# A change to a kernel

A Trainium2 kernel in raw Bass. Each change is traced through the code before it is run; then its result is given, and at the end why.

## The inputs

From the reference program:

~~~python
D_MODEL = 1024
BATCH = 1
SEQ = 1024
DEPTH = 2
N_MIXERS = 3
EPS = 1e-6
D_FF = 4 * D_MODEL
MLSTM_HEADS = 4
MLSTM_DV = D_MODEL // MLSTM_HEADS
MLSTM_DQK = MLSTM_DV // 2
MLSTM_CHUNK = 128
GATE_SOFTCAP = 15.0
MLSTM_QK = MLSTM_HEADS * MLSTM_DQK
MLSTM_IN = 2 * MLSTM_QK + 2 * D_MODEL + 2 * MLSTM_HEADS
DIFF_HEADS = 8
DIFF_DH = D_MODEL // (2 * DIFF_HEADS)
DIFF_DV = 2 * DIFF_DH
Q_BLOCK = 128
ROPE_THETA = 10000.0
SSD_INNER = 2 * D_MODEL
SSD_HEADDIM = 64
SSD_HEADS = SSD_INNER // SSD_HEADDIM
SSD_GROUPS = 8
SSD_STATE = 128
SSD_CONV = 4
SSD_CHUNK = 128
SSD_BC = SSD_GROUPS * SSD_STATE
SSD_CONV_DIM = SSD_INNER + 2 * SSD_BC
SSD_IN = SSD_INNER + SSD_CONV_DIM + SSD_HEADS
kernel_name = 'hybrid_mlstm_diffattn_ssd_trunk'
~~~

The reference program's inputs, by name, type and shape:

~~~text
x: float32 [1, 1024, 1024]
ln_mix: float32 [2, 1024]
ln_mlp: float32 [2, 1024]
w_up: float32 [2, 1024, 4096]
w_down: float32 [2, 4096, 1024]
ln_f: float32 [1024]
mlstm_w_in: float32 [1, 1024, 3080]
mlstm_b_gate: float32 [1, 8]
mlstm_norm: float32 [1, 1024]
mlstm_w_out: float32 [1, 1024, 1024]
diff_w_in: float32 [1, 1024, 3072]
diff_lam: float32 [1, 4, 64]
diff_norm: float32 [1, 128]
diff_w_out: float32 [1, 1024, 1024]
ssd_w_in: float32 [0, 1024, 6176]
ssd_conv_w: float32 [0, 4, 4096]
ssd_conv_b: float32 [0, 4096]
ssd_dt_bias: float32 [0, 32]
ssd_A_log: float32 [0, 32]
ssd_D: float32 [0, 32]
ssd_norm: float32 [0, 2048]
ssd_w_out: float32 [0, 2048, 1024]
~~~

## The kernel

This version passes the check below. Parts that the changes do not touch are left out, as marked.

~~~python
import math
import concourse.bass as bass
from concourse import mybir
from contextlib import ExitStack
import numpy as np
D = 1024
S = 1024
P = 128
NT = D // P
HALF = S // 2
NB = S // P
DFF = 4 * D
# ... lines 13 to 15 left out
AH = 8
EPS = 1e-6
CAP = 15.0
NEG = -1e30
BATCHES = [-(-(m + 1) // 3) for m in range(NB)]
BEFORE = [sum(BATCHES[:m]) for m in range(NB)]
BATCH = sum(BATCHES)
RSQRT_LINKS = 9
# ... lines 24 to 34 stand in the diff
    dh = D // (2 * AH)
    inv = (np.float32(10000.0) ** (-np.arange(0, dh, 2, dtype=np.float32) / np.float32(dh))).astype(np.float32)
    ang = np.arange(S, dtype=np.float32)[None, :] * inv[:, None]
    c, s = np.cos(ang), np.sin(ang)
    return (np.concatenate([c, c, c, c], 0).astype(np.float32),
            np.concatenate([-s, s, -s, s], 0).astype(np.float32))
class Chain:
# ... lines 42 to 47 left out
    def turn(self, start, index, per):
        self.base, self.n = start + index * per, 0
    def straight(self, start):
        self.base, self.n = start, 0
class Feed:
    def __init__(self, do, total):
        self.do, self.total, self.at = do, total, 0
    def __call__(self, n):
        end = min(self.at + n, self.total)
        self.do(self.at, end)
        self.at = end
def trunk(nc, x, ln_mix, ln_mlp, w_up, w_down, ln_f, m_w_in, m_b, m_norm, m_w_out,
# ... lines 60 to 64 left out
    G_MIX = [1, 1 + 24 + 8]
    G_OUT = [g + 24 for g in G_MIX]
# ... lines 67 to 121 left out
    with ExitStack() as ctx:
        def sem(name):
            return ctx.enter_context(nc.semaphore(name))
        def sb(name, shape, dt=f32, stack=ctx):
            return stack.enter_context(nc.sbuf_tensor(name, shape, dt))
        h = sb("h", [P, NT, S])
        rstd_bc = sb("rstd_bc", [P, 2, HALF])
        acc = sb("acc", [P, 2, HALF])
# ... lines 130 to 133 left out
        ident = sb("ident", [P, P])
# ... lines 135 to 138 left out
        again = sb("again", [P, 1])
        gbias = sb("gbias", [36, 2])
        small = sb("small", [P, 12, NB])
# ... lines 142 to 162 left out
        one = ((hi_low, hi_high), (lo_low, lo_high))
# ... lines 164 to 176 left out
        with ExitStack() as s:
            a_next = sb("a_next", [P, 3, S], stack=s)
            swap = sb("swap", [P, 2, S], stack=s)
            q_hi = sb("q_hi", [P, 2, S], f32r, stack=s)
            q_lo = sb("q_lo", [P, 2, S], f32r, stack=s)
# ... lines 182 to 184 left out
            ee = sb("ee", [P, 2, S], stack=s)
            at = sb("at", [P, NB, P], stack=s)
# ... lines 187 to 218 left out
        ROW = [0, 2, 1, 3, 4]
        mgain = gains[:, 5 * NT:6 * NT]
        gain_rows = relu[0:6 * NT + 1, 1, 0:P]
        vtok = relu[:, :, :].rearrange("p a b -> p (a b)").rearrange("p (n d) -> p n d", d=P)
        o8 = sq[:, :, :].rearrange("p a b -> p (a b)").rearrange("p (n d) -> p n d", d=P)
        dps = ctx.enter_context(nc.psum_tensor("dps", [P, 2, HALF], f32))
        aps = ctx.enter_context(nc.psum_tensor("aps", [P, 4, HALF], f32))
        mps = ctx.enter_context(nc.psum_tensor("mps", [P, 2, HALF], f32))
# ... lines 227 to 241 left out
        evac = sem("evac")
# ... lines 243 to 273 left out
        swapped = [sem("q_swapped"), sem("k_swapped")]
        pool_rot, rot_ready, qk_hi, qk_ready = sem("pool_rot"), sem("rot_ready"), sem("qk_hi"), sem("qk_ready")
        q_lo_ready, q_repeated = sem("q_lo_ready"), sem("q_repeated")
        vt_done, vt_ready = sem("vt_done"), sem("vt_ready")
        s_done, max_ready, exp_done = sem("s_done"), sem("max_ready"), sem("exp_done")
        comb_ready, t_done, t_out = sem("comb_ready"), sem("t_done"), sem("t_out")
        pv_done, o_out = sem("pv_done"), sem("o_out")
        on_ready = sem("on_ready")
        oy_done, oy_out = sem("oy_done"), sem("oy_out")
# ... lines 283 to 286 left out
        def _(sp):
# ... lines 288 to 304 left out
            sp.wait_ge(const_ok, 1)
            for j in range(2):
                sp.dma_start(w_raw[:, 0, :, 32 * j:32 * j + MH],
                             m_w_in[0][:, gcol0 + MH * j:gcol0 + MH * (j + 1)]
# ... lines 309 to 314 stand in the diff
                    for p in range(6):
                        if layer == 0:
                            w = m_w
                            base, step = [(1024, 256), (1152, 256), (512, 128), (0, 128),
                                          (2048, 256), (2176, 256)][p]
                            col = base + step * i
                            if p == 3 and not first:
                                col = (step - 1) * i + sp.snap(i + 0)
# ... lines 323 to 328 stand in the diff
                                load_x(3, NT)
                                sp.wait_ge(gate_split, 1)
                            load_panel(None, slot, tiles(w, col))
                        else:
                            load_panel(g + p, slot, tiles(w, col))
                        if first and p == 1:
                            sp.wait_ge(act_ready, 32 * layer + 16)
                            sp.dma_start(hspill, h[:, :, :]).then_inc(spilled, 16)
                six(0, True)
                with sp.Fori(1, 4) as i:
                    six(i)
# ... lines 340 to 346 stand in the diff
                    else:
                        sp.wait_ge(hid_ready, HID_OUT[layer] + LATE[layer] + t - EARLY[layer] + 1)
                    sp.dma_start(h[:, t], hspill[:, t]).then_inc(reloaded[t >= EARLY[layer]], 16)
                with sp.Fori(1, 4) as i:
# ... lines 351 to 373 left out
            def mlp_loads(layer):
                if layer == 0:
                    sp.wait_ge(y_out, 4 * MH)
                else:
                    sp.wait_ge(oy_out, 2 * AH)
# ... lines 379 to 439 left out
        def _(pool):
            nc.gpsimd.memset(w_raw[:, 0], 0.0).then_inc(const_ok, 1)
            nc.gpsimd.memset(ident[:, :], 0.0).then_inc(pool_chain, 1)
# ... lines 443 to 468 left out
            for n in range(2, 2 * NT):
# ... lines 470 to 472 left out
                nc.gpsimd.tensor_tensor(acc[:, n % 2], acc[:, n % 2], sq[:, n % 2], ALU.add).then_inc(x_added, 1)
# ... lines 474 to 478 left out
            def split_early(layer):
                hi, lo = one
                pool.wait_ge(half_done, 2 * G_OUT[layer])
                for t in range(EARLY[layer]):
                    if layer == 0:
                        pool.wait_ge(y_out, 4 * (t * P // MV + 1))
                    else:
                        pool.wait_ge(oy_out, 2 * (t + 1))
# ... lines 487 to 495 left out
            def rotate(hd, j):
                x, partner = a_next[:, j], swap[:, j]
                pool.wait_ge(swapped[j], 64 * hd + 64)
# ... lines 499 to 501 left out
                nc.gpsimd.tensor_tensor(x, x, partner, ALU.add).then_inc(rot_ready, 1)
# ... lines 503 to 559 left out
        def _(pe):
            def half_panel(g, slot, half, hi, lo, ready=None, base=0, hook=None):
                if half == 0:
                    pe.wait_ge(w_split, g)
                pe.wait_ge(evac, 2 * g + half - 1)
# ... lines 565 to 575 left out
            def dense(x_in, g0, slot0, start, end):
                for u in range(start, end):
                    p, half, k = u // 16, (u // 8) % 2, u % 8
                    g, slot = g0 + p, (slot0 + p) % 2
                    if k == 0:
                        if half == 0:
                            pe.wait_ge(w_split, g)
                        pe.wait_ge(evac, 2 * g + half - 1)
                    rh, rl = (piece(t, k, half) for t in x_in)
                    nc.tensor.matmul(dps[:, half], w_hi[:, slot, k], rh, start=(k == 0), stop=False)
                    nc.tensor.matmul(dps[:, half], w_lo[:, slot, k], rh, start=False, stop=False)
                    last = nc.tensor.matmul(dps[:, half], w_hi[:, slot, k], rl, start=False, stop=(k == NT - 1))
                    if k == NT - 1:
                        last.then_inc(half_done, 1)
# ... lines 590 to 698 left out
            def early_tile(layer, s, half):
                for k in range(EARLY[layer]):
                    if EARLY_AT[layer][k] != s:
                        continue
                    if k == half == 0:
                        pe.wait_ge(w_split, G_OUT[layer])
                        pe.wait_ge(evac, 2 * G_OUT[layer])
                    pe.wait_ge(y_early, EARLY[0] * layer + k + 1)
                    out_tile(layer, half, k)
# ... lines 708 to 718 left out
            for s in range(NT + 2):
# ... lines 720 to 728 left out
                if s == 0:
                    pe.wait_ge(gain_ld, 16 * 5)
                    n_rows = 6 * NT + 1
                    nc.tensor.transpose(mps[:, 1, 0:n_rows], gain_rows,
                                        ident[0:n_rows, 0:n_rows]).then_inc(gain_done, 1)
                if s >= 2:
# ... lines 735 to 737 left out
                    for half in range(2):
                        pe.wait_ge(act_ready, 2 * d + half + 1)
                        rh, rl = (piece(v, d, half) for v in one)
# ... lines 741 to 747 left out
            half_panel(G_MIX[0], G_MIX[0] % 2, 0, *one, hook=lambda: broadcast_rstd(0))
            half_panel(G_MIX[0], G_MIX[0] % 2, 1, *one)
            def gate_transposes():
                pe.wait_ge(gate_act, 2)
                for c in range(NB):
                    last = nc.tensor.transpose(aps[:, c // 4, (c % 4) * P:(c % 4 + 1) * P],
                                               g_out[:, c * P:(c + 1) * P], ident[:, :])
                last.then_inc(gt_done, 1)
            def mlstm_core(hd, feed, early=lambda s, half: None):
                feed(8)
                pe.wait_ge(rowsel_ready, 2 * hd + 1)
                for half in range(2):
                    last = nc.tensor.matmul(aps[:, half], ones[:, :], rowsel[:, half], start=True, stop=True)
                last.then_inc(rb_done, 1)
                pe.wait_ge(rowsel_ready, 2 * hd + 2)
                for half in range(2):
                    last = nc.tensor.matmul(aps[:, 2 + half], ones[:, :], selrow[:, half * HALF:(half + 1) * HALF],
                                            start=True, stop=True)
                last.then_inc(rb_done, 1)
                feed(4)
                pe.wait_ge(nm_ready, hd + 1)
                for s in range(NB + 1):
                    if s < NB:
# ... lines 771 to 775 left out
                        nc.tensor.transpose(aps[:, b, 0:P], mk_cur[:, tok], ident[:, :])
                        for j in range(2):
                            nc.tensor.transpose(aps[:, b, (1 + j) * P:(2 + j) * P], mv_cur[:, j, tok], ident[:, :])
                        nc.tensor.matmul(aps[:, b, 3 * P:4 * P], mk_cur[:, tok], mq_cur[:, tok],
                                         start=True, stop=True).then_inc(a_done, 1)
                        feed(3)
                    if s >= 1:
                        early(s, 0)
# ... lines 784 to 789 left out
                        nc.tensor.matmul(aps[:, 2 + b, 0:MV + 1], pm[:, b], vt[:, b], start=True, stop=False)
                        nc.tensor.matmul(aps[:, 2 + b, 0:MV + 1], qs[:, b], st[:, b], start=False, stop=True)
                        nc.tensor.matmul(mps[:, 0, 0:MV + 1], kw[:, b], vt[:, b],
                                         start=True, stop=True).then_inc(n_done, 1)
                        feed(2 if s < NB else 20)
                        early(s, 1)
                for j in range(2):
                    pe.wait_ge(hy_ready, 2 * hd + j + 1)
                    for c in range(NB):
                        last = nc.tensor.transpose(aps[:, 2 * j + c // 4, (c % 4) * P:(c % 4 + 1) * P],
                                                   hn[:, c, j * P:(j + 1) * P], ident[:, :])
                last.then_inc(hy_done, 1)
            panels(G_MIX[0], G_MIX[0] % 2, 6, *one, skip=1)
            gate_transposes()
            with pe.Fori(0, MH - 1) as hd:
                feed = Feed(lambda u, v: dense(one, G_MIX[0] + 6 * (hd + 1), G_MIX[0] % 2, u, v), 6 * 16)
                mlstm_core(hd, feed)
                feed(6 * 16)
            mlstm_core(MH - 1, lambda n: None, lambda s, half: early_tile(0, s, half))
            out_product(0)
            mlp(0)
# ... lines 811 to 818 stand in the diff
                        e = max(min(w, o + HALF), o + 2 * P)
                        to = aps[:, 2 * c + o // HALF, 0:e - o]
                        nc.tensor.matmul(to, q_hi[:, c, rows_], k_st[:, c, o:e], start=True, stop=False)
# ... lines 822 to 836 stand in the diff
                last.then_inc(vt_done, 1)
# ... lines 838 to 889 stand in the diff
            def out_block(n):
                for j in range(2):
                    if n >= 3:
                        pe.wait_ge(f_out[j], n - 2)
                    for d in range(4):
                        last = nc.tensor.transpose(out_bank(n, j)[:, d * P:(d + 1) * P],
                                                   h[:, 4 * j + d, n * P:(n + 1) * P], ident[:, :])
# ... lines 897 to 907 left out
        def _(act):
# ... lines 909 to 913 left out
            def emit(e, d, half, n, ready, value):
# ... lines 915 to 921 left out
                last = nc.scalar.activation((acc if e == 0 and d == 0 else sq)[:, half], src, ACT.Square)
                if e == 0:
                    last = nc.scalar.activation(piece(one[0], d, half), src, ACT.Copy,
                                                scale=gain[:, ROW[e], d:d + 1])
                elif half == tokens(1):
                    last = nc.scalar.activation(b_ring[d // 4][:, 0, d % 4], src, ACT.Copy,
                                                scale=gain[:, ROW[e], d:d + 1])
                last.then_inc(emit_hi, 1)
            ch = Chain(act, act_chain)
            def split_y(layer):
                for half in range(2):
                    if layer == 0:
                        act.wait_ge(y_out, 4 * (MH - 1) + 2 * (half + 1))
                    else:
                        act.wait_ge(oy_out, 2 * (AH - 1) + half + 1)
                    for t in range(EARLY[layer], NT):
                        cut = slice(half * HALF, (half + 1) * HALF)
                        nc.scalar.activation(piece(one[0], t, half), h[:, t, cut], ACT.Copy).then_inc(ysplit, 1)
            def emissions(e, g):
                for d in range(NT):
                    for half in range(2):
                        emit(e, d, half, 16 * e + 2 * d + half,
                             evac, 2 * (g + d) + half + 1)
                    if d >= NT - 2:
                        a_split(e // 2, 0, d - (NT - 2))
            def a_split(layer, unit, j):
# ... lines 948 to 967 left out
                nc.scalar.activation(kt_view(A_HI[a % 3]), half_of(RAW[name], q), ACT.Copy).then_inc(a_hi, 1)
            def b_split(layer, unit, s, q):
# ... lines 970 to 975 left out
                if unit == 0:
# ... lines 977 to 979 left out
                    if s == 5:
                        for n in range(2):
                            d = 4 + 2 * q + n
                            last = nc.scalar.activation(to[:, n], h_block(2, 2, q)[:, n], ACT.Copy,
                                                        scale=gain[:, ROW[2 * layer + 1], d:d + 1])
# ... lines 985 to 1001 left out
            def minuend(layer, q):
                for n in range(2):
                    d = 2 * q + n
                    last = nc.scalar.activation(a22d[:, d], h_block(1, 2, q)[:, n], ACT.Copy,
                                                scale=gain[:, ROW[2 * layer + 1], d:d + 1])
                last.then_inc(x12_ready, 1)
            def copy_out(layer, unit, s, q):
                act.wait_ge(hs_done, half_stage(layer, unit, s, q))
                if s == 0:
                    nc.scalar.activation(tiles_of(h11, q), x_bank(q), ACT.Copy).then_inc(p1_read, 1)
                elif s == 2:
                    nc.scalar.activation(tiles_of(h22, q), z_bank(q), ACT.Copy).then_inc(p5_read, 1)
                elif s == 3:
                    nc.scalar.activation(tiles_of(h12, q), x_bank(q), ACT.Copy).then_inc(u2_read, 1)
            def square(layer, c, block, q):
# ... lines 1017 to 1021 left out
                nc.scalar.activation(t, t, ACT.Square).then_inc(h_ready, 1)
            def last_emit(layer, n):
# ... lines 1024 to 1046 left out
                nc.scalar.activation(to, h[:, d, cut], ACT.Copy,
                                     scale=gain[:, ROW[e], d:d + 1]).then_inc(emit_hi, 1)
# ... lines 1049 to 1109 left out
            def last_emits(layer, s, q):
                at = {(4, 0): (0, 2), (4, 1): (2, 4), (5, 0): (4, 6), (5, 1): (6, 8), (6, 0): (8, 10),
                      (6, 1): (10, 16)}.get((s, q), (0, 0))
                for n in range(*at):
# ... lines 1114 to 1122 left out
            ch.link(nc.scalar.activation(g_ti, g_z[0:MH], ACT.Tanh, scale=1.0 / CAP, bias=gbias[0:MH, 1:2]))
            ch.link(nc.scalar.activation(g_tf, g_z[32:32 + MH], ACT.Tanh, scale=1.0 / CAP,
                                         bias=gbias[32:32 + MH, 1:2]))
            ch.link(nc.scalar.activation(g_ex, g_tf, ACT.Exp, scale=-CAP))
            nc.scalar.activation(g_nlf, g_ex, ACT.Ln, bias=1.0)
            nc.scalar.activation(g_li, g_ti, ACT.Copy, scale=CAP).then_inc(gate_act, 1)
# ... lines 1129 to 1133 left out
            nc.scalar.activation(rows[32:32 + MH], g_astate, ACT.Exp, scale=-1.0)
            nc.scalar.activation(rows[0:MH], g_m, ACT.Copy, scale=-1.0).then_inc(gate_act, 1)
            act.wait_ge(gates_ready, 1)
            def mlstm_core(hd):
                g = G_MIX[0] + 6 * hd
                act.wait_ge(evac, 2 * (g + 6))
                nc.scalar.activation(mo[:, :, :], mo[:, :, :], ACT.Sigmoid).then_inc(sig_ready, 1)
                act.wait_ge(nm_ready, hd + 1)
                for s in range(NB + 1):
                    if s < NB:
# ... lines 1144 to 1147 left out
                        nc.scalar.activation(kw[:, b], aps[:, b, 0:P], ACT.Copy, scale=cols[:, 2, c, ds(hd, 1)])
                        nc.scalar.activation(vt[:, b, 0:MV], aps[:, b, P:3 * P], ACT.Copy).then_inc(v_ready, 1)
# ... lines 1150 to 1153 left out
                    if s >= 1:
                        c, n, b = s - 1, 8 * hd + s - 1, (s - 1) % 2
                        act.wait_ge(n_done, n + 1)
                        nc.scalar.activation(hn[:, c], aps[:, 2 + b, 0:MV + 1], ACT.Copy)
                        nc.scalar.activation(mps[:, 1, b * MV:(b + 1) * MV], aps[:, 2 + b, 0:MV], ACT.Square,
                                             accum_out=small[:, 3, c:c + 1]).then_inc(num_out, 1)
            with act.Fori(0, MH) as hd:
                mlstm_core(hd)
            split_y(0)
            emissions(1, G_OUT[0])
            mlp(0)
            act.wait_ge(hs_done, half_stage(0, UNITS - 1, 6, 1))
# ... lines 1166 to 1190 stand in the diff
                    act.wait_ge(max_ready, 2 * n + c + 1)
                    if m >= 1 and c == 0:
                        act.wait_ge(t_done, BATCH * hd + BEFORE[m])
                    nc.scalar.activation(ee[:, c, 0:w], flat(aps[:, 2 * c:2 * c + 2])[:, 0:w],
                                         ACT.Exp, bias=small[:, 7 + c, m:m + 1],
                                         accum_out=small[:, 9 + c, m:m + 1]).then_inc(exp_done, 1)
            def attention_start(hd):
                exponentials(hd, 0)
                act.wait_ge(vt_done, hd + 1)
                for j in range(2):
# ... lines 1201 to 1242 stand in the diff
            split_y(1)
            emissions(3, G_OUT[1])
            mlp(1)
            act.wait_ge(rstd_ready, 5)
            for n in range(NB):
                act.wait_ge(ft_done, 2 * n + 2)
                nc.scalar.activation(fout[:, n, HALF:D], out_bank(n, 1), ACT.Copy,
                                     scale=rstd[:, n:n + 1]).then_inc(f_out[1], 1)
        @block.vector
        def _(dve):
            ch = Chain(dve, dve_chain)
            def emit(e, d, half, n):
                cut = slice(half * HALF, (half + 1) * HALF)
                dve.wait_ge(emit_hi, n + 1)
                if e == 0:
                    nc.vector.scalar_tensor_tensor(piece(one[1], d, half), h[:, d, cut], gain[:, ROW[e], d:d + 1],
                                                   piece(one[0], d, half).bitcast(f32), ALU.mult,
                                                   ALU.subtract).then_inc(act_ready, 1)
                    return
                nc.vector.tensor_tensor(acc[:, half], acc[:, half], sq[:, half], ALU.add).then_inc(act_ready, 1)
# ... lines 1263 to 1267 left out
            def rsqrt(v, y, t):
                ch.link(nc.vector.tensor_scalar(y.bitcast(i32), v.bitcast(i32), -0.5, float(0x5F3759DF),
                                                ALU.mult, ALU.add))
                for step in range(3):
# ... lines 1272 to 1274 left out
                    if step < 2:
                        ch.link(last)
                return last
            def norm(e, sums=mps):
                dve.wait_ge(ss_done, e + 1)
                ch.link(nc.vector.tensor_scalar(small[:, 0], sums[:, 0, 0:NB], 1.0 / D, EPS, ALU.mult, ALU.add))
                rsqrt(small[:, 0], rstd[:, :], small[:, 1]).then_inc(rstd_ready, 1)
                if e in (0, 2):
                    dve.wait_ge(bc_done, e + 1)
                    nc.vector.tensor_copy(rstd_bc[:, 0], aps[:, 0])
                    ch.link(nc.vector.tensor_copy(rstd_bc[:, 1], aps[:, 1]))
            def take(g, half, dst, scale=1.0):
                dve.wait_ge(half_done, 2 * g + half + 1)
                nc.vector.scalar_tensor_tensor(dst, dps[:, half], scale, rstd_bc[:, half], ALU.mult,
                                               ALU.mult).then_inc(evac, 1)
            def add_h(g, d, half):
                cut = slice(half * HALF, (half + 1) * HALF)
                dve.wait_ge(half_done, 2 * g + half + 1)
                nc.vector.tensor_tensor(h[:, d, cut], h[:, d, cut], dps[:, half:half + 1] if
                                        isinstance(d, bass.DynSlice) else dps[:, half],
                                        ALU.add).then_inc(evac, 1)
            def split_y(layer):
                hi, lo = one
# ... lines 1298 to 1305 left out
            def out_product(layer):
                nc.vector.memset(acc[:, :, :], 0.0)
                for d in range(NT):
                    late = d >= EARLY[layer]
                    dve.wait_ge(reloaded[late], 16 * sum((LATE if late else EARLY)[:layer + 1]))
# ... lines 1311 to 1418 left out
            def mlp_rstd(layer):
                dve.wait_ge(bc_done, 2 * layer + 2)
                ch.link(nc.vector.tensor_copy(rstd_bc[:, :, :], mps[:, 0:2]))
                nc.vector.memset(acc[:, :, :], 0.0).then_inc(bc_read, 1)
# ... lines 1423 to 1531 left out
            def last_emits(layer, s, q):
                at = {(4, 0): (0, 2), (4, 1): (2, 4), (5, 0): (4, 6), (5, 1): (6, 8), (6, 0): (8, 10),
# ... lines 1534 to 1540 left out
            for s in range(NT + 1):
                if s < NT:
                    dve.wait_ge(xt_done, s + 1)
                    for half in range(2):
                        nc.vector.tensor_copy(h[:, s, half * HALF:(half + 1) * HALF],
                                              aps[:, 2 * (s % 2) + half]).then_inc(xt_copied, 1)
                if s == 0:
                    dve.wait_ge(gain_done, 1)
                    nc.vector.tensor_copy(gains[:, :], mps[:, 1, 0:6 * NT + 1]).then_inc(gain_ready, 1)
# ... lines 1550 to 1557 left out
            for half in range(2):
# ... lines 1559 to 1561 left out
                last.then_inc(evac, 1)
            dve.wait_ge(evac, 2)
# ... lines 1564 to 1618 left out
            nc.vector.memset(small[:, 0, 0:1], 0.0).then_inc(gates_ready, 1)
            def mlstm_core(hd, feed):
                dve.wait_ge(evac, 2 * (G_MIX[0] + 6 * hd + 4))
# ... lines 1622 to 1629 left out
                for half in range(2):
                    nc.vector.tensor_tensor(nm[:, half].rearrange("p (n l) -> p n l", l=P),
                                            aps[:, half].rearrange("p (n l) -> p n l", l=P),
                                            mask_sl[:, :].unsqueeze(1).broadcast_to([P, 4, P]), ALU.add)
                for half in range(2):
                    last = nc.vector.tensor_copy(sc[:, half], aps[:, 2 + half])
                last.then_inc(nm_ready, 1)
                feed(4)
                dve.wait_ge(nm_ready, hd + 1)
                for s in range(NB + 1):
                    if s < NB:
# ... lines 1641 to 1646 left out
                        nc.vector.tensor_tensor(pm[:, b], em[:, b], aps[:, b, 3 * P:4 * P],
                                                ALU.mult).then_inc(p_ready, 1)
                        feed(3)
                    if s >= 1:
                        c, n, b = s - 1, 8 * hd + s - 1, (s - 1) % 2
                        dve.wait_ge(n_done, n + 1)
                        nc.vector.scalar_tensor_tensor(st[:, 1 - b], st[:, b],
                                                       sc[:, c // 4, (c % 4 + 1) * P - 1:(c % 4 + 1) * P],
                                                       mps[:, 0, 0:MV + 1], ALU.mult,
                                                       ALU.add).then_inc(st_ready, 1)
                        feed(2 if s < NB else 6)
                dve.wait_ge(num_out, 8 * hd + 8)
                den = hn[:, :, MV]
                ch.link(nc.vector.scalar_tensor_tensor(small[:, 7], den, -1.0, den, ALU.mult, ALU.max))
                ch.link(nc.vector.tensor_tensor(small[:, 7], small[:, 7],
                                                cols[:, 1, :, ds(hd, 1)].rearrange("p a b -> p (a b)"), ALU.max))
                ch.link(nc.vector.reciprocal(small[:, 8], small[:, 7]))
                ch.link(nc.vector.tensor_tensor(small[:, 9], small[:, 8], small[:, 8], ALU.mult))
                ch.link(nc.vector.tensor_tensor(small[:, 9], small[:, 9], small[:, 3], ALU.mult))
                ch.link(nc.vector.tensor_scalar(small[:, 4], small[:, 9], 1.0 / MV, EPS, ALU.mult, ALU.add))
                ch.link(rsqrt(small[:, 4], small[:, 10], small[:, 5]))
                ch.link(nc.vector.tensor_tensor(small[:, 10], small[:, 10], small[:, 8], ALU.mult))
                for j in range(2):
                    part = hn[:, :, j * P:(j + 1) * P]
                    nc.vector.tensor_tensor(part, part, small[:, 10].unsqueeze(2).broadcast_to([P, NB, P]),
                                            ALU.mult).then_inc(hy_ready, 1)
                feed(8)
# ... lines 1674 to 1676 left out
                for half in range(2):
                    for j in range(2):
                        cut = slice(half * HALF, (half + 1) * HALF)
                        nc.vector.scalar_tensor_tensor(h[:, ds(2 * hd + j, 1), cut].rearrange("p a b -> p (a b)"),
                                                       aps[:, 2 * j + half], mgain[:, ds(2 * hd + j, 1)],
                                                       mo[:, j, cut], ALU.mult, ALU.mult).then_inc(y_out, 1)
                dve.wait_ge(y_out, 4 * hd + 4)
            PER_HEAD = 9 + RSQRT_LINKS
            dve.wait_ge(gate_act, 2)
            start = ch.base + ch.n
            with dve.Fori(0, MH - 1) as hd:
                ch.turn(start, hd, PER_HEAD)
                feed = Feed(lambda u, v: mlstm_takes(hd + 1, u, v), 6 * 16)
                mlstm_core(hd, feed)
                assert ch.n == PER_HEAD
                feed(6 * 16)
            ch.straight(start + PER_HEAD * (MH - 1))
# ... lines 1694 to 1701 left out
            def attention_takes(p0, j0, start, end):
                for u in range(start, end):
                    if u % 8 == 7:
                        p, half = u // 16, (u // 8) % 2
# ... lines 1706 to 1723 stand in the diff
                    dve.wait_ge(s_done, 2 * n + c + 1)
                    diag = aps[:, 2 * c + m // 4, (m % 4) * P:(m % 4 + 1) * P]
                    ch.link(nc.vector.tensor_tensor(diag, diag, mask_qk[:, :], ALU.add))
                    nc.vector.tensor_reduce(small[:, 7 + c, m:m + 1], flat(aps[:, 2 * c:2 * c + 2])[:, 0:w],
                                            AX.X, ALU.max, negate=True).then_inc(max_ready, 1)
            def combine(hd, m):
                n, w = 8 * hd + m, P * (m + 1)
                dve.wait_ge(exp_done, 2 * n + 2)
                nc.vector.reciprocal(small[:, 11, m:m + 1], small[:, 9, m:m + 1])
                ch.link(nc.vector.reciprocal(small[:, 0, m:m + 1], small[:, 10, m:m + 1]))
                ch.link(nc.vector.tensor_scalar(small[:, 1, m:m + 1], small[:, 0, m:m + 1],
# ... lines 1735 to 1780 stand in the diff
            norm(4)
            dve.wait_ge(rstd_ready, 5)
            for n in range(NB):
                dve.wait_ge(ft_done, 2 * n + 1)
# ... lines 1785 to 1801 left out
~~~

## The check

Each version is built for the chip and then run in the instruction-level simulator with its race detector on. The run must end, and the outputs must be finite and agree with the reference within bounds. A version can fail by a data race, a semaphore race, a deadlock, NaN or inf, wrong values, a read of memory that it has not written, or a refusal by the build. The simulator fills memory that was never written with NaN and refuses most reads of bytes that still belong to an earlier tile.

## Change 1, to the kernel above

~~~diff
--- before.py
+++ after.py
@@ -24,11 +24,11 @@
 FEED_AT = [(2, 0, 0), (2, 3, 2), (2, 2, 2), (1, 2, 2), (1, 2, 2), (0, 2, 1), (1, 2, 1), (1, 2, 1),
            (1, 3, 4)]
 FEED = 3 * 16
-FEED_LAST_AT = [(3, 0, 0), (2, 2, 2), (1, 2, 1), (1, 1, 1), (1, 1, 0), (0, 1, 0), (1, 1, 0), (1, 1, 0),
+FEED_LAST_AT = [(2, 0, 0), (2, 3, 2), (1, 2, 1), (1, 1, 1), (1, 1, 0), (0, 1, 0), (1, 1, 0), (1, 1, 0),
                 (1, 3, 3)]
+STARTED = sum(FEED_AT[0]) + sum(FEED_AT[1])
 FEED_LAST = 2 * 16
 assert sum(map(sum, FEED_AT[:NB])) < 40
-SWAP_AT = [1, 3]
 MAP = [slice(0, 64), slice(64, 128)]
 LAM_INIT = 0.8 - 0.6 * math.exp(-0.3 * 1)
 def rope_constants():
@@ -309,6 +309,26 @@
                              .rearrange("(t p) n -> p t n", p=P)).then_inc(gate_ld, 16)
             load_x(1, 3)
             m_w, a_w = m_w_in[0], a_w_in[0]
+            def swap_halves(hd, j):
+                sp.wait_ge(evac, 2 * (G_MIX[1] + 3 * hd + j + 1))
+                for q, r in enumerate([32, 0, 96, 64]):
+                    sp.dma_start(swap[32 * q:32 * q + 32, j], a_next[r:r + 32, j]).then_inc(swapped[j], 16)
+            def repeat_q(hd):
+                sp.wait_ge(qk_hi, 4 * hd + 2)
+                for c in range(2):
+                    sp.dma_start(q_hi[MAP[1 - c], c].bitcast(f32), q_hi[MAP[c], c].bitcast(f32)).then_inc(q_repeated, 16)
+                sp.wait_ge(q_lo_ready, hd + 1)
+                for c in range(2):
+                    sp.dma_start(q_lo[MAP[1 - c], c].bitcast(f32), q_lo[MAP[c], c].bitcast(f32)).then_inc(q_repeated, 16)
+            def staged(i, p):
+                if p % 3 == 1:
+                    if p == 1:
+                        repeat_q(2 * i - 2)
+                    else:
+                        repeat_q(2 * i - 1)
+                    swap_halves(2 * i - 1 + p // 3, 0)
+                elif p % 3 == 2:
+                    swap_halves(2 * i - 1 + p // 3, 1)
             def mixer_loads(layer):
                 def six(i, first=False):
                     g = G_MIX[layer] + 6 * i
@@ -323,6 +343,10 @@
                         else:
                             w = a_w
                             col = (p % 3) * D + (2 * i + p // 3) * P
+                            if not first:
+                                staged(i, p)
+                            elif p >= 4:
+                                swap_halves(0, p - 4)
                         slot = (G_MIX[layer] + p) % 2
                         if first and layer == 0 and p < 2:
                             if p == 1:
@@ -340,7 +364,13 @@
                 w = (m_w_out if layer == 0 else a_w_out)[0]
                 for p in range(2):
                     g = G_OUT[layer] + p
+                    if layer == 1 and p == 1:
+                        repeat_q(AH - 2)
+                        swap_halves(AH - 1, 0)
                     load_panel(g, g % 2, tiles(w, p * P))
+                if layer == 1:
+                    swap_halves(AH - 1, 1)
+                    repeat_q(AH - 1)
                 for t in range(NT):
                     if t < EARLY[layer]:
                         sp.wait_ge(y_early, EARLY[0] * layer + t + 1)
@@ -811,8 +841,10 @@
             def scores(hd, m, first=False):
                 n = 8 * hd + m
                 w = max(P * (m + 1), 2 * P)
+                if m == 4 and not first:
+                    pe.wait_ge(oy_out, 2 * hd)
                 for c in range(2):
-                    if not first:
+                    if m > 0 or not first:
                         pe.wait_ge(exp_done, 2 * (n - 1) + c + 1)
                     rows_ = slice(m * P, (m + 1) * P)
                     for o in range(0, w, HALF):
@@ -822,15 +854,13 @@
                         last = nc.tensor.matmul(to, q_lo[:, c, rows_], k_st[:, c, o:e],
                                                 start=False, stop=True)
                     last.then_inc(s_done, 1)
-            def attention_start(hd, feed, first=False):
+            def attention_start(hd, first=False):
                 pe.wait_ge(q_repeated, 64 * hd + 64)
                 pe.wait_ge(qk_ready, hd + 1)
                 scores(hd, 0, first)
-                feed(FEED)
+                pe.wait_ge(evac, 2 * (G_MIX[1] + 3 * hd + 3))
                 if not first:
-                    attention_end(hd - 1)
-                    pe.wait_ge(oy_out, 2 * hd)
-                pe.wait_ge(evac, 2 * (G_MIX[1] + 3 * hd + 3))
+                    pe.wait_ge(o_out, 8 * hd)
                 for n in range(NB):
                     last = nc.tensor.transpose(mps[:, n // 4, (n % 4) * P:(n % 4 + 1) * P],
                                                a_next[:, 2, n * P:(n + 1) * P], ident[:, :])
@@ -838,52 +868,68 @@
             def attention_end(hd):
                 pe.wait_ge(on_ready, hd + 1)
                 for n in range(NB):
-                    last = nc.tensor.transpose(mps[:, n // 4, (n % 4) * P:(n % 4 + 1) * P],
+                    last = nc.tensor.transpose(aps[:, 1 + 2 * (n // 4), (n % 4) * P:(n % 4 + 1) * P],
                                                o8[:, n], ident[:, :])
                 last.then_inc(oy_done, 1)
-            def attention_core(hd, feed, early, plan=FEED_AT):
-                feed(plan[0][0])
-                for s in range(1, NB + 1):
+            def values(hd, m, feed, between):
+                n = 8 * hd + m
+                pe.wait_ge(comb_ready, n + 1)
+                if m == 0:
+                    pe.wait_ge(vt_ready, hd + 1)
+                else:
+                    pe.wait_ge(o_out, n)
+                for t in range(BATCHES[m]):
+                    u = BEFORE[m] + t
+                    if u >= 2:
+                        pe.wait_ge(t_out, BATCH * hd + u - 1)
+                    for j in range(3 * t, min(3 * t + 3, m + 1)):
+                        last = nc.tensor.transpose(mps[:, u % 2, (j % 3) * P:(j % 3 + 1) * P],
+                                                   ee[:, 0, j * P:(j + 1) * P], ident[:, :])
+                    last.then_inc(t_done, 1)
+                feed(between)
+                pe.wait_ge(t_out, BATCH * hd + BEFORE[m] + BATCHES[m])
+                for j in range(m + 1):
+                    last = nc.tensor.matmul(mps[:, 0, 3 * P:4 * P], at[:, j],
+                                            vtok[:, j], start=(j == 0), stop=(j == m))
+                last.then_inc(pv_done, 1)
+            def attention_first(hd, feed, first=False):
+                feed(FEED_AT[0][0])
+                scores(hd, 1, first)
+                feed(FEED_AT[1][0])
+                if not first:
+                    attention_end(hd - 1)
+                values(hd, 0, feed, FEED_AT[1][1])
+                feed(FEED_AT[1][2])
+            def attention_rest(hd, feed, early, plan=FEED_AT, first=False):
+                for s in range(2, NB + 1):
                     if s < NB:
-                        scores(hd, s)
+                        scores(hd, s, first)
                     feed(plan[s][0])
                     early(s, 0)
-                    m, n = s - 1, 8 * hd + s - 1
-                    pe.wait_ge(comb_ready, n + 1)
-                    if m == 0:
-                        pe.wait_ge(vt_ready, hd + 1)
-                    else:
-                        pe.wait_ge(o_out, n)
-                    for t in range(BATCHES[m]):
-                        u = BEFORE[m] + t
-                        if u >= 2:
-                            pe.wait_ge(t_out, BATCH * hd + u - 1)
-                        for j in range(3 * t, min(3 * t + 3, m + 1)):
-                            last = nc.tensor.transpose(mps[:, u % 2, (j % 3) * P:(j % 3 + 1) * P],
-                                                       ee[:, 0, j * P:(j + 1) * P], ident[:, :])
-                        last.then_inc(t_done, 1)
-                    feed(plan[s][1])
-                    pe.wait_ge(t_out, BATCH * hd + BEFORE[m] + BATCHES[m])
-                    for j in range(m + 1):
-                        last = nc.tensor.matmul(mps[:, 0, 3 * P:4 * P], at[:, j],
-                                                vtok[:, j], start=(j == 0), stop=(j == m))
-                    last.then_inc(pv_done, 1)
+                    values(hd, s - 1, feed, plan[s][1])
                     feed(plan[s][2])
                     early(s, 1)
             pe.wait_ge(p2_read, read_at(0, UNITS - 1, 0))
             first_panel(G_MIX[1], 2)
             panels(G_MIX[1], G_MIX[1] % 2, 4, *one, skip=1)
-            def one_head(i, a, total=FEED, plan=FEED_AT):
+            def head_feed(i, a, total=FEED):
                 g = G_MIX[1] + 3 * (a + 1) + 1
-                feed = Feed(lambda u, v: dense(one, g + 6 * i, g % 2, u, v), total)
-                attention_core(2 * i + a, feed, lambda s, half: None, plan)
-                attention_start(2 * i + a + 1, feed)
-            attention_start(0, lambda n: None, first=True)
+                return Feed(lambda u, v: dense(one, g + 6 * i, g % 2, u, v), total)
+            def one_head(i, a, total=FEED, plan=FEED_AT, last=False):
+                hd = 2 * i + a
+                feed = head_feed(i, a, total)
+                feed.at = STARTED
+                attention_rest(hd, feed, lambda s, half: None, plan)
+                attention_start(hd + 1)
+                feed(FEED)
+                attention_first(hd + 1, (lambda n: None) if last else head_feed(i, a + 1))
+            attention_start(0, first=True)
+            attention_first(0, head_feed(0, 0), first=True)
             with pe.Fori(0, AH // 2 - 1) as i:
                 for a in range(2):
                     one_head(i, a)
-            one_head(AH // 2 - 1, 0, FEED_LAST, FEED_LAST_AT)
-            attention_core(AH - 1, lambda n: None, lambda s, half: early_tile(1, s, half))
+            one_head(AH // 2 - 1, 0, FEED_LAST, FEED_LAST_AT, last=True)
+            attention_rest(AH - 1, lambda n: None, lambda s, half: early_tile(1, s, half))
             attention_end(AH - 1)
             out_product(1)
             mlp(1)
@@ -1166,25 +1212,14 @@
             act.wait_ge(act_ready, 16 * 3)
             act.dma_start(cosb[:, :], cos_t).then_inc(cs_ld, 16)
             act.dma_start(sinb[:, :], sin_t).then_inc(cs_ld, 16)
-            def swap_halves(hd, j):
-                act.wait_ge(evac, 2 * (G_MIX[1] + 3 * hd + j + 1))
-                for q, r in enumerate([32, 0, 96, 64]):
-                    act.dma_start(swap[32 * q:32 * q + 32, j], a_next[r:r + 32, j]).then_inc(swapped[j], 16)
-            def split_q(hd):
-                act.wait_ge(rot_ready, 2 * hd + 1)
-                for c in range(2):
-                    nc.scalar.activation(q_hi[MAP[c], c], a_next[MAP[c], 0], ACT.Copy).then_inc(qk_hi, 1)
+            def split_q(hd, c):
+                if c == 0:
+                    act.wait_ge(rot_ready, 2 * hd + 1)
+                nc.scalar.activation(q_hi[MAP[c], c], a_next[MAP[c], 0], ACT.Copy).then_inc(qk_hi, 1)
             def split_k(hd):
                 act.wait_ge(rot_ready, 2 * hd + 2)
                 for c in range(2):
                     nc.scalar.activation(k_st[MAP[c], c], a_next[MAP[c], 1], ACT.Copy).then_inc(qk_hi, 1)
-            def repeat_q(hd):
-                act.wait_ge(qk_hi, 4 * hd + 2)
-                for c in range(2):
-                    act.dma_start(q_hi[MAP[1 - c], c].bitcast(f32), q_hi[MAP[c], c].bitcast(f32)).then_inc(q_repeated, 16)
-                act.wait_ge(q_lo_ready, hd + 1)
-                for c in range(2):
-                    act.dma_start(q_lo[MAP[1 - c], c].bitcast(f32), q_lo[MAP[c], c].bitcast(f32)).then_inc(q_repeated, 16)
             def exponentials(hd, m):
                 n, w = 8 * hd + m, P * (m + 1)
                 for c in range(2):
@@ -1201,42 +1236,44 @@
                     last = nc.scalar.activation(vtok[:, 4 * j:4 * j + 4],
                                                 mps[:, j].rearrange("p (n d) -> p n d", d=P), ACT.Copy)
                 last.then_inc(vt_ready, 1)
+            def step(hd, s, more=False, follows=True):
+                m, n = s - 1, 8 * hd + s - 1
+                for t in range(BATCHES[m]):
+                    u = BEFORE[m] + t
+                    k = min(3, m + 1 - 3 * t)
+                    act.wait_ge(t_done, BATCH * hd + u + 1)
+                    if m >= 1 and t == 0:
+                        act.wait_ge(pv_done, n)
+                    nc.scalar.activation(at[:, 3 * t:3 * t + k],
+                                         mps[:, u % 2, 0:k * P].rearrange("p (n d) -> p n d", d=P),
+                                         ACT.Copy).then_inc(t_out, 1)
+                if s < NB:
+                    exponentials(hd, s)
+                elif more:
+                    split_k(hd + 1)
+                if s == NB - 1 and more:
+                    split_q(hd + 1, 0)
+                act.wait_ge(pv_done, n + 1)
+                if m == 0 and follows:
+                    act.wait_ge(oy_done, hd)
+                nc.scalar.activation(o8[:, m], mps[:, 0, 3 * P:4 * P], ACT.Copy,
+                                     scale=small[:, 11, m:m + 1])
+                nc.scalar.activation(acc[:, m % 2, 0:P], mps[:, 0, 3 * P:4 * P], ACT.Square,
+                                     scale=small[:, 11, m:m + 1],
+                                     accum_out=small[:, 3, m:m + 1]).then_inc(o_out, 1)
+                if s == NB - 1 and more:
+                    split_q(hd + 1, 1)
             def attention_core(hd, more):
-                for s in range(1, NB + 1):
-                    m, n = s - 1, 8 * hd + s - 1
-                    if s == NB and more:
-                        split_q(hd + 1)
-                    for t in range(BATCHES[m]):
-                        u = BEFORE[m] + t
-                        k = min(3, m + 1 - 3 * t)
-                        act.wait_ge(t_done, BATCH * hd + u + 1)
-                        if m >= 1 and t == 0:
-                            act.wait_ge(pv_done, n)
-                        nc.scalar.activation(at[:, 3 * t:3 * t + k],
-                                             mps[:, u % 2, 0:k * P].rearrange("p (n d) -> p n d", d=P),
-                                             ACT.Copy).then_inc(t_out, 1)
-                    if s < NB:
-                        exponentials(hd, s)
-                    elif more:
-                        split_k(hd + 1)
-                        repeat_q(hd + 1)
-                    b = m % 2
-                    act.wait_ge(pv_done, n + 1)
-                    nc.scalar.activation(o8[:, m], mps[:, 0, 3 * P:4 * P], ACT.Copy,
-                                         scale=small[:, 11, m:m + 1])
-                    nc.scalar.activation(acc[:, b, 0:P], mps[:, 0, 3 * P:4 * P], ACT.Square,
-                                         scale=small[:, 11, m:m + 1],
-                                         accum_out=small[:, 3, m:m + 1]).then_inc(o_out, 1)
-                    if s in SWAP_AT and more:
-                        swap_halves(hd + 1, SWAP_AT.index(s))
+                for s in range(2, NB + 1):
+                    step(hd, s, more)
                 if more:
                     attention_start(hd + 1)
-            swap_halves(0, 0)
-            swap_halves(0, 1)
-            split_q(0)
+                    step(hd + 1, 1)
+            for c in range(2):
+                split_q(0, c)
             split_k(0)
-            repeat_q(0)
             attention_start(0)
+            step(0, 1, follows=False)
             with act.Fori(0, AH - 1) as hd:
                 attention_core(hd, True)
             attention_core(AH - 1, False)
@@ -1706,18 +1743,19 @@
                         j = (j0 + p) % 3
                         take(G_MIX[1] + p0 + p, half, a_next[:, j, half * HALF:(half + 1) * HALF],
                              64 ** -0.5 if j == 0 else 1.0)
-            def split_qk(hd):
+            def split_q(hd):
                 for c in range(2):
                     dve.wait_ge(qk_hi, 4 * hd + c + 1)
                     last = nc.vector.tensor_tensor(q_lo[MAP[c], c], a_next[MAP[c], 0],
                                                    q_hi[MAP[c], c].bitcast(f32), ALU.subtract)
                 last.then_inc(q_lo_ready, 1)
+                dve.wait_ge(q_lo_ready, hd + 1)
+            def split_k(hd):
                 for c in range(2):
                     dve.wait_ge(qk_hi, 4 * hd + c + 3)
                     last = nc.vector.tensor_tensor(k_st[MAP[1 - c], c], a_next[MAP[c], 1],
                                                    k_st[MAP[c], c].bitcast(f32), ALU.subtract)
                 last.then_inc(qk_ready, 1)
-                dve.wait_ge(q_lo_ready, hd + 1)
             def mask_and_max(hd, m):
                 n, w = 8 * hd + m, P * (m + 1)
                 for c in range(2):
@@ -1735,46 +1773,62 @@
                                                 small[:, 9, m:m + 1], lamc[:, 0:1], ALU.mult, ALU.mult))
                 nc.vector.scalar_tensor_tensor(ee[:, 0, 0:w], ee[:, 1, 0:w], small[:, 1, m:m + 1],
                                                ee[:, 0, 0:w], ALU.mult, ALU.add).then_inc(comb_ready, 1)
-            def attention_core(hd, feed, more, plan=FEED_AT):
-                feed(plan[0][0])
-                for s in range(1, NB):
-                    mask_and_max(hd, s)
-                    combine(hd, s)
-                    feed(sum(plan[s]))
-                if more:
-                    split_qk(hd + 1)
+            def head_norm(hd):
                 dve.wait_ge(o_out, 8 * hd + 8)
                 ch.link(nc.vector.tensor_scalar(small[:, 4], small[:, 3], 1.0 / (D // AH), EPS, ALU.mult,
                                                 ALU.add))
                 ch.link(rsqrt(small[:, 4], small[:, 2], small[:, 5]))
                 nc.vector.tensor_tensor(o8, o8, small[:, 2].unsqueeze(2).broadcast_to([P, NB, P]),
                                         ALU.mult).then_inc(on_ready, 1)
-                if more:
-                    mask_and_max(hd + 1, 0)
+            def head_out(hd):
                 dve.wait_ge(oy_done, hd + 1)
                 dve.wait_ge(spilled, 32)
                 for half in range(2):
                     nc.vector.tensor_scalar(flat(h[:, ds(hd, 1), half * HALF:(half + 1) * HALF]),
-                                            mps[:, half], again[:, 0:1], None, ALU.mult).then_inc(oy_out, 1)
-                if more:
-                    combine(hd + 1, 0)
-                    feed(FEED)
+                                            aps[:, 1 + 2 * half], again[:, 0:1], None, ALU.mult).then_inc(oy_out, 1)
+            def attention_first(hd, feed):
+                feed(FEED_AT[0][0])
+                mask_and_max(hd, 1)
+                combine(hd, 1)
+                feed(sum(FEED_AT[1]))
+            def attention_rest(hd, feed, plan=FEED_AT):
+                for s in range(2, NB):
+                    mask_and_max(hd, s)
+                    combine(hd, s)
+                    feed(sum(plan[s]))
+            def head_feed(hd, total=FEED):
+                return Feed(lambda u, v: attention_takes(3 * hd + 4, 1, u, v), total)
             attention_takes(0, 0, 0, 3 * 16)
-            split_qk(0)
+            split_q(0)
+            split_k(0)
             attention_takes(0, 0, 3 * 16, 4 * 16)
             mask_and_max(0, 0)
             combine(0, 0)
-            def one_head(hd, total=FEED, plan=FEED_AT):
-                attention_core(hd, Feed(lambda u, v: attention_takes(3 * hd + 4, 1, u, v), total), True, plan)
+            attention_first(0, head_feed(0))
+            def one_head(hd, total=FEED, plan=FEED_AT, last=False):
+                feed = head_feed(hd, total)
+                feed.at = STARTED
+                attention_rest(hd, feed, plan)
+                split_q(hd + 1)
+                feed(sum(plan[NB]))
+                split_k(hd + 1)
+                mask_and_max(hd + 1, 0)
+                head_norm(hd)
+                combine(hd + 1, 0)
+                feed(FEED)
+                attention_first(hd + 1, (lambda n: None) if last else head_feed(hd + 1))
+                head_out(hd)
             PER_HEAD = 2 + 4 * NB + RSQRT_LINKS
             start = ch.base + ch.n
             with dve.Fori(0, AH - 2) as hd:
                 ch.turn(start, hd, PER_HEAD)
                 one_head(hd)
-                assert ch.n == PER_HEAD
+                assert ch.n == PER_HEAD, ch.n
             ch.straight(start + PER_HEAD * (AH - 2))
-            one_head(AH - 2, FEED_LAST, FEED_LAST_AT)
-            attention_core(AH - 1, lambda n: None, False)
+            one_head(AH - 2, FEED_LAST, FEED_LAST_AT, last=True)
+            attention_rest(AH - 1, lambda n: None)
+            head_norm(AH - 1)
+            head_out(AH - 1)
             split_y(1)
             out_product(1)
             mlp(1)
~~~

### Trace

1. Hunks in order.
 - Constants: `FEED_LAST_AT` starts (2,0,0),(2,3,2); `STARTED` is new; `SWAP_AT` goes.
 - SP: gains `swap_halves`, `repeat_q` and `staged`, placed between panel loads and around the two output-panel loads. Touches swap, q_hi, q_lo, swapped, q_repeated.
 - PE: `scores` gets an oy_out wait at m == 4. `attention_start` loses its inner `feed(FEED)` and `attention_end`, and gains an o_out wait. `attention_end` moves from mps to aps banks 1 and 3. `values`, `attention_first` and `attention_rest` replace the core. `one_head` is reordered.
 - ACT: its DMAs go; `split_q` is split per c; `step` gains `wait_ge(oy_done, hd)`.
 - DVE: `split_q`, `split_k`, `head_norm` and `head_out` are separated; `head_out` reads aps 1 and 3.

2. SP sequence. six(0): p=4 does swap(0,0), p=5 does swap(0,1). i=1: p=1 does repeat(0), swap(1,0); p=2 swap(1,1); p=4 repeat(1), swap(2,0); p=5 swap(2,1). i=3 ends with repeat(5), swap(6,0), swap(6,1). The output loads then do repeat(6), swap(7,0), swap(7,1), repeat(7). Every head occurs once, so `64 * hd + 64` on both semaphores is reachable. Pool's order of splits and rotations is left out and is not guessed.

3. Can a swap overwrite `swap[:, 0]` while Pool still reads it? swap(h,0) follows repeat(h-1), which waits for `qk_hi, 4 * hd + 2`. ACT raises that after `rot_ready, 2 * hd + 1`, which rotate(h-1,0) raises. For j=1, SP waits for K(h)'s evac, and DVE takes K(h) after `split_k(h-1)`. Both are ordered.

4. q_hi for hd+1 is written in step 7, while scores(hd,7) read the old one. `split_q(hd + 1, 0)` follows `exponentials(hd, 7)`, whose `max_ready` waits come after `s_done` for both c. PE has finished reading. q_lo is written by DVE after its own mask_and_max(hd,7). The qk_hi order remains q, q, k, k.

5. PSUM banks. `attention_end(hd-1)` writes aps 1 and 3 after scores(hd,1). The previous users were scores(hd-1,7), and scores(hd,0) waited for their `exp_done`. Scores with m ≤ 3 have w ≤ 512 and stay in banks 0 and 2. At m == 4 `pe.wait_ge(oy_out, 2 * hd)` holds PE until head_out(hd-1) has read. In the Trainium skill's PSUM page different banks do not collide, so DVE and ACT on 0 and 2 beside PE on 1 and 3 are safe.

6. o8 and small[:, 3]: step(hd+1,1) overwrites column 0. `act.wait_ge(oy_done, hd)` with its own head index means attention_end of the previous head, which follows `on_ready` and hence head_norm's reads. That closes it.

7. Chain count per loop trip: six mask/combine pairs in `attention_rest`, one for m=0 and one for m=1, four links each, make 32 = 4*NB. head_norm adds 2 + RSQRT_LINKS. PER_HEAD matches.

8. Feed in an ordinary trip. The running sums of FEED_AT are 2, 9, 15, 20, 25, 28, 32, 36, 44. `STARTED` = 9 agrees with attention_first's 2 + 2 + 3 + 2. Units 0..15 are K(hd+1), 16..31 V(hd+1), 32..47 Q(hd+2). After `attention_rest` PE has issued 44 units, so V(hd+1), ending at unit 31, is complete. `attention_start(hd + 1)` then waits `evac, 2 * (G_MIX[1] + 3 * hd + 3)` with the new head: V's second half. DVE takes unit 31 in plan[6]. The wait is met. Q's half 0 (unit 39) is taken after DVE's split_q(hd+1), which waited for ACT's read of a_next[:, 0].

9. The last feeding trip, hd = 6, has total FEED_LAST = 32 and FEED_LAST_AT. Sums: 2, 9, 13, 16, 18, 19, 21, 23, 30. `feed.at = STARTED` sets 9; `attention_rest` feeds s = 2..8 and ends at 30. Units 30 and 31, the last two k-steps of V7's half 1, remain.

10. Who issues those two units? In PE's `one_head` the next lines are `attention_start(hd + 1)` and only then `feed(FEED)`. Within attention_start(7), scores(7,0) go out, then comes `pe.wait_ge(evac, 2 * (G_MIX[1] + 3 * hd + 3))` = 2*(G+24). The removed code had `feed(FEED)` inside attention_start, ahead of this wait; it is now behind it.

11. Is 2*(G+24) really V7's second half? head_feed(3,0) starts at panel G + 4 + 18 = G+22, K7, so units 16..31 are panel G+23, V7. `dense` waits `evac, 2 * g + half - 1` before a half, so evac counts two per panel, and all panels through G+23 give 2*(G+24). For comparison, `swap_halves(hd, 0)` waits 2*(G+3hd+1) for Q(hd), the same convention. Without half 1 the count stays at 2*(G+24) - 1.

12. Can DVE raise it otherwise? `take` for u=31 waits `half_done, 2 * g + half + 1`, incremented only by the matmul with `k == NT - 1`, unit 31. DVE feeds 30, does split_k(7), mask(7,0), head_norm(6), combine(7,0), then `feed(FEED)` reaches u=31 and waits for half_done. PE waits for evac and, with an in-order instruction stream, cannot reach its own `feed(FEED)`. The cycle has no exit and depends on no timing.

13. Other engines at that point: ACT in attention_start(7) finishes its exponentials and waits for `vt_done`, which PE issues after the blocked wait. Nothing there releases PE.

14. The remaining places found no race in the printed lines; the values of EARLY_AT, which would matter because s now begins at 2, are left out. The cycle in steps 9 to 12 is certain on every schedule. The forecast is that the earlier heads run, and the run stops as head 7 begins, with PE waiting for evac and DVE for half_done.

Verdict before the run: it deadlocks (chance of passing: 3 in 100).

### Result

The version deadlocked.

~~~text
DeadlockException: Deadlock detected!
simulate(): machine quiescent with 16 timeline(s) still parked — deadlock:
  core 0 I-1211: parked on SemWait { wait: SyncWait { sync_type: semaphore, id: 120, ant_name: Some("half_done"), wait_mode: sem_ge_imm, wait_value: Some(114), wait_reg: None }, receive_overhead_ns: 8 }
  core 0 I-12155: parked on SemWait { wait: SyncWait { sync_type: semaphore, id: 198, ant_name: Some("vt_done"), wait_mode: sem_ge_reg, wait_value: None, wait_reg: Some("Activation_tmp_12152") }, receive_overhead_ns: 8 }
  core 0 I-15151: parked on SemWait { wait: SyncWait { sync_type: semaphore, id: 120, ant_name: Some("half_done"), wait_mode: sem_ge_imm, wait_value: Some(114), wait_reg: None }, receive_overhead_ns: 7 }
[cut]
~~~

## Trying a fix

Steps 9 to 12 found it. `half_done` 114 is 2 * (G_MIX[1] + 23) + 1 + 1 with G_MIX[1] = 33: DVE's take of unit 31 in V7, and equally Pool's `2 * G_OUT[1]`. The `vt_done` line is ACT's, as step 13 says. PE must issue units 30 and 31 before its V wait.

~~~diff
--- before.py
+++ after.py
@@ -921,6 +921,6 @@
                 feed.at = STARTED
                 attention_rest(hd, feed, lambda s, half: None, plan)
+                feed(FEED)
                 attention_start(hd + 1)
-                feed(FEED)
                 attention_first(hd + 1, (lambda n: None) if last else head_feed(i, a + 1))
             attention_start(0, first=True)
~~~

PE now issues units 30 and 31 before `attention_start(7)`, so DVE can take V7's second half and raise `evac`. In ordinary trips only units 44 to 47 move, inside an open half, so `dense` adds no wait; counts and DVE's order stay. The risk is in what the deadlock hid: the tail of head 7, where `early_tile` is now called only from s = 2 and the values of EARLY_AT are left out. Chance of passing: 85 in 100.

The patched version passed the check.

The run confirms that issuing units 30 and 31 before the V wait ends the deadlock, and that head 7's tail passes with `early_tile` called from s = 2; the patched version was not run on a chip. That Pool holds one of the `half_done` waits remains likely, not shown. The fault is cured. Ordinary trips give up units 44 to 47 as work behind `scores(hd + 1, 0)`; moving `feed(FEED)` in the last trip alone would do.

## Why change 1 failed

The rule comes from the code: PE issues in program order, so a wait for `evac` may stand only behind the matmuls whose result DVE takes to raise it. Before the change, `feed(FEED)` inside `attention_start` issued whatever a plan had left over, so a plan that fell short of its total did no harm.

A chip would hang too (not run): the Trainium skill's overview gives each engine its own instruction stream, synchronized only through semaphores.

The trace in hindsight. The forecast was right, by the real cause. Steps 9 to 12 decided it, and they hold.

Step 1 is too broad in saying that ACT's DMAs go: the `swap_halves` and `repeat_q` DMAs go, while ACT still issues the `cosb` and `sinb` loads. Nothing later rests on it. Step 13 left out Pool, which likely holds the other wait for `half_done`. Steps 2 and 14 marked left-out lines: Pool's order and `EARLY_AT`. The failing run does not reach the early tiles of layer 1; the patched version keeps `s` starting at 2 and passes, so that doubt is settled for the simulator. The trace named no second fault, and the run of the patched version showed none.

To carry over. When a feed of leftover work moves out of a function and past a wait, sum each plan up to that wait, the shortened last plan separately, and check that the awaited unit has already been issued.
